# A change to a kernel

A Trainium2 kernel in Tile. Each change is traced through the code before it is run; then its result is given, and at the end why.

## The inputs

From the reference program:

~~~python
D_MODEL = 1024
BATCH = 1
SEQ = 256
DEPTH = 2
RMS_EPS = 1e-6
SSD_WIDTH = D_MODEL
SSD_HEAD_DIM = 64
SSD_HEADS = SSD_WIDTH // SSD_HEAD_DIM
SSD_GROUPS = 2
SSD_HEADS_PER_GROUP = SSD_HEADS // SSD_GROUPS
SSD_STATE = 64
SSD_CONV = 4
SSD_CHUNK = 128
SSD_CONV_DIM = SSD_WIDTH + 2 * SSD_GROUPS * SSD_STATE
GLA_HEADS = 8
GLA_VALUE_WIDTH = D_MODEL
GLA_KEY_WIDTH = D_MODEL // 2
GLA_HEAD_K = GLA_KEY_WIDTH // GLA_HEADS
GLA_HEAD_V = GLA_VALUE_WIDTH // GLA_HEADS
GLA_GATE_RANK = 16
GLA_GATE_NORMALIZER = 16.0
GLA_CHUNK = 64
EVEN_SPLITS = (SSD_WIDTH, SSD_CONV_DIM, SSD_HEADS, GLA_KEY_WIDTH, GLA_KEY_WIDTH, GLA_VALUE_WIDTH, GLA_GATE_RANK, GLA_VALUE_WIDTH)
EVEN_IN_WIDTH = sum(EVEN_SPLITS)
EVEN_MIX_WIDTH = SSD_WIDTH + GLA_VALUE_WIDTH
MOBA_HEADS = 16
MOBA_HEAD_DIM = 64
MOBA_WIDTH = MOBA_HEADS * MOBA_HEAD_DIM
MOBA_BLOCK = 256
MOBA_TOPK = 3
MOBA_Q_CHUNK = 32
ODD_IN_WIDTH = 4 * MOBA_WIDTH
N_EVEN = (DEPTH + 1) // 2
N_ODD = DEPTH // 2
def setup_inputs(seed: int = 0) -> dict:
    key = jax.random.key(seed)
    ks = jax.random.split(key, 20)
    nrm = jax.random.normal
    f32 = jnp.float32
    dt_init = jnp.exp(jax.random.uniform(ks[6], (N_EVEN, SSD_HEADS), f32, np.log(1e-3), np.log(1e-1)))
    return {
        'x': nrm(ks[0], (BATCH, SEQ, D_MODEL), f32),
        'even_norm': 1.0 + 0.02 * nrm(ks[1], (N_EVEN, D_MODEL), f32),
        'even_w_in': nrm(ks[2], (N_EVEN, D_MODEL, EVEN_IN_WIDTH), f32) * D_MODEL ** -0.5,
        'even_conv_w': nrm(ks[3], (N_EVEN, SSD_CONV, SSD_CONV_DIM), f32) * SSD_CONV ** -0.5,
        'even_conv_b': 0.02 * nrm(ks[4], (N_EVEN, SSD_CONV_DIM), f32),
        'even_a_log': jnp.log(jax.random.uniform(ks[5], (N_EVEN, SSD_HEADS), f32, 1.0, 16.0)),
        'even_dt_bias': dt_init + jnp.log(-jnp.expm1(-dt_init)),
        'even_d_skip': 1.0 + 0.1 * nrm(ks[7], (N_EVEN, SSD_HEADS), f32),
        'even_ssd_norm': 1.0 + 0.02 * nrm(ks[8], (N_EVEN, SSD_WIDTH), f32),
        'even_gate_w2': nrm(ks[9], (N_EVEN, GLA_GATE_RANK, GLA_KEY_WIDTH), f32) * GLA_GATE_RANK ** -0.5,
        'even_gate_b': 0.1 * nrm(ks[10], (N_EVEN, GLA_KEY_WIDTH), f32),
        'even_gla_norm': 1.0 + 0.02 * nrm(ks[11], (N_EVEN, GLA_HEAD_V), f32),
        'even_w_out': nrm(ks[12], (N_EVEN, EVEN_MIX_WIDTH, D_MODEL), f32) * EVEN_MIX_WIDTH ** -0.5,
        'odd_norm': 1.0 + 0.02 * nrm(ks[13], (N_ODD, D_MODEL), f32),
        'odd_w_in': nrm(ks[14], (N_ODD, D_MODEL, ODD_IN_WIDTH), f32) * D_MODEL ** -0.5,
        'odd_w_out': nrm(ks[15], (N_ODD, MOBA_WIDTH, D_MODEL), f32) * MOBA_WIDTH ** -0.5,
        'final_norm': 1.0 + 0.02 * nrm(ks[16], (D_MODEL,), f32),
    }
def setup_inputs(seed=0):
    import zlib
    import numpy as np
    out = dict(_drawn_inputs(seed))
    spreads = {}
    factors = {'even_conv_b': 4.038,
     'even_ssd_norm': 5.808,
     'even_gate_b': 3.917,
     'even_gla_norm': 7.981,
     'odd_norm': 8.0,
     'final_norm': 2.857}
    for name, (base, spread) in spreads.items():
        noise = np.random.default_rng([zlib.crc32(name.encode()), seed]).standard_normal(out[name].shape)
        drawn = base * np.exp(spread * noise) if base else spread * noise
        out[name] = jnp.asarray(drawn.astype(out[name].dtype))
    for name, factor in factors.items():
        out[name] = (out[name] * factor).astype(out[name].dtype)
    return out
~~~

## The kernel

This version passes the check below.

~~~python
import heapq
from contextlib import ExitStack
import numpy as np
import concourse.bass as bass
import concourse.tile as tile
from concourse import mybir
from concourse._compat import with_exitstack
F32 = mybir.dt.float32
F32R = mybir.dt.float32r
AF = mybir.ActivationFunctionType
ALU = mybir.AluOpType
AX = mybir.AxisListType
P = 128
T = 256
D = 1024
KB = D // P
EPS = 1e-6
NEG = -1e30
NW = 7
ORDER_B = (8, 9, 0, 10, 1, 11, 2, 12, 3, 13, 4, 14, 5, 15, 6, 16, 7, 17)
C_EN, C_SN, C_ON = 0, 8, 16
C_CW, C_CB, C_GB, C_DS, C_GN = 24, 64, 74, 78, 86
C_DTB, C_AL = 87, 103
C_N = 119
M_ID, M_TRI, M_MASK = 0, 128, 384
M_N = 768
@with_exitstack
def trunk(ctx, tc, xT_d, x_d, cst_d, mat_d, gw2_d, fn_d, wa_d, wb_d, wc_d, wv_d, wp_d, wf_d, out_d):
    nc = tc.nc
    V, S, G, TE = nc.vector, nc.scalar, nc.gpsimd, nc.tensor
    cpool = ctx.enter_context(tc.tile_pool(name="consts", bufs=1))
    wraw = ctx.enter_context(tc.tile_pool(name="wraw", bufs=4))
    whi = ctx.enter_context(tc.tile_pool(name="whi", bufs=NW))
    wlo = ctx.enter_context(tc.tile_pool(name="wlo", bufs=NW))
    big = ctx.enter_context(tc.tile_pool(name="big", bufs=1))
    tmp = ctx.enter_context(tc.tile_pool(name="tmp", bufs=2))
    sm = ctx.enter_context(tc.tile_pool(name="sm", bufs=2))
    psg = ctx.enter_context(tc.tile_pool(name="psg", bufs=4, space=bass.MemoryType.PSUM))
    psm = ctx.enter_context(tc.tile_pool(name="psm", bufs=4, space=bass.MemoryType.PSUM))
    ctx.enter_context(tc.manual_schedule(engines={mybir.EngineType.PE}))
    def pg(name):
        return psg.tile([P, 512], F32, name=name, tag="g")
    def pm(name):
        return psm.tile([P, 512], F32, name=name, tag="m")
    def fetch(src, kbs, cols, name):
        raw = wraw.tile([P, kbs, cols], F32, name="r_" + name, tag="raw")
        nc.sync.dma_start(raw, src)
        return raw
    def split(raw, kbs, cols, name):
        hi = whi.tile([P, kbs, cols], F32R, name="h_" + name, tag="hi")
        lo = wlo.tile([P, kbs, cols], F32R, name="l_" + name, tag="lo")
        S.activation(hi, raw, AF.Copy)
        V.tensor_sub(lo, raw, hi.bitcast(F32))
        return hi, lo
    pieces, index, got, raws = [], {}, [], []
    def plan(key, src, kbs, cols):
        index[key] = len(pieces)
        pieces.append((key, src, kbs, cols))
    def prefetch(end):
        for j in range(len(got), min(len(pieces), end)):
            k_, src, kbs, cols = pieces[j]
            name = "_".join(str(q_) for q_ in k_)
            if j >= len(raws):
                raws.append(fetch(src, kbs, cols, name))
            got.append(split(raws[j], kbs, cols, name))
    def need(key, oldest=None):
        i = index[key]
        prefetch(index[oldest or key] + NW)
        return got[i]
    def plan_tm(name, src):
        for q_ in range(4):
            plan((name, q_), src[:, 2 * q_:2 * q_ + 2, :], 2, src.shape[2])
    for k0, n_ in ((0, 1), (1, 1), (2, 2), (4, 2), (6, 2)):
        plan(("a0", k0), wa_d[0][:, k0:k0 + n_, :], n_, 416)
    for j in ORDER_B:
        plan(("b", j), wb_d[j], KB, P)
    for c in range(1, 5):
        plan_tm(f"a{c}", wa_d[c])
    for j in range(18, 26):
        plan(("b", j), wb_d[j], KB, P)
    for n in range(2):
        plan_tm(f"c1{n}", wc_d[n, 1])
    for n in range(2):
        plan_tm(f"c0{n}", wc_d[n, 0])
    for n in range(2):
        plan_tm(f"v{n}", wv_d[n])
    for j in range(24):
        plan(("p", j), wp_d[j], KB, P)
    for n in range(2):
        plan_tm(f"f{n}", wf_d[n])
    clock = {"now": 0.0, "seq": 0}
    waiting = []
    def spend(ns):
        clock["now"] += ns
    def spawn(gen, delay=0.0):
        clock["seq"] += 1
        heapq.heappush(waiting, (clock["now"] + delay, clock["seq"], gen))
    def step():
        _, _, gen = heapq.heappop(waiting)
        try:
            spawn(gen, next(gen))
        except StopIteration:
            pass
    def due():
        while waiting and waiting[0][0] <= clock["now"]:
            step()
    def drain():
        while waiting:
            clock["now"] = max(clock["now"], waiting[0][0])
            step()
    def mm(out, lhsT, rhs, start=True, stop=True):
        m, n = lhsT.shape[-1], 1
        for d_ in rhs.shape[1:]:
            n *= d_
        TE.matmul(out, lhsT, rhs, start=start, stop=stop)
        spend(max(m / 1.2, n / 2.4) if lhsT.dtype == F32R else 2 * max(m / 1.2, n / 1.2))
    def tr(out, in_):
        TE.transpose(out, in_, ident)
        spend(107)
    def mm3(ps, ahi, alo, bhi, blo, first, last):
        mm(ps, ahi, bhi, first, False)
        mm(ps, ahi, blo, False, False)
        mm(ps, alo, bhi, False, last)
        due()
    xT = big.tile([P, KB, T], F32, name="xT", tag="xT")
    cst = cpool.tile([P, C_N], F32, name="cst")
    mat = cpool.tile([P, M_N], F32, name="mat")
    gw2 = cpool.tile([16, 512], F32, name="gw2")
    nc.scalar.dma_start(cst, cst_d)
    j = 0
    for k0, n_ in ((0, 1), (1, 1), (2, 2), (4, 2), (6, 2)):
        nc.sync.dma_start(xT[:, k0:k0 + n_, :], xT_d[:, k0:k0 + n_, :])
        if j < 4:
            k_, src, kbs, cols = pieces[j]
            raws.append(fetch(src, kbs, cols, "_".join(str(q_) for q_ in k_)))
            j += 1
    ident = mat[:, M_ID:M_ID + P]
    tri = [mat[:, M_TRI + P * i:M_TRI + P * i + P] for i in range(2)]
    mask = mat[:, M_MASK:M_MASK + 3 * P]
    ones = cpool.tile([P, 1], F32, name="ones")
    mhalf = cpool.tile([P, 2], F32, name="mhalf")
    V.memset(ones, 1.0)
    V.memset(mhalf, -0.5)
    scanm = big.tile([P, 16, 64], F32, name="scanm", tag="s3")
    G.memset(scanm, 1.0)
    G.memset(scanm[:, :, 0:1], 0.0)
    hhi = big.tile([P, KB, T], F32R, name="hhi", tag="hhi")
    hlo = big.tile([P, KB, T], F32R, name="hlo", tag="hlo")
    xsq = big.tile([P, KB, T], F32, name="xsq", tag="y")
    for kb in range(KB):
        en = cst[:, C_EN + kb:C_EN + kb + 1]
        V.tensor_scalar(hhi[:, kb, :], xT[:, kb, :], en, None, op0=ALU.mult)
        V.scalar_tensor_tensor(hlo[:, kb, :], xT[:, kb, :], en, hhi[:, kb, :].bitcast(F32),
                               op0=ALU.mult, op1=ALU.subtract)
    prefetch(1)
    prefetch(2)
    for k4 in range(4):
        S.activation(xsq[:, 2 * k4:2 * k4 + 2, :], xT[:, 2 * k4:2 * k4 + 2, :], AF.Square)
    for w in (4, 2, 1):
        G.tensor_tensor(xsq[:, 0:w, :], xsq[:, 0:w, :], xsq[:, w:2 * w, :], op=ALU.add)
    def rms_from_sum(ss, n, width, name):
        v = sm.tile([P, n], F32, name=name + "_v", tag=name + "_v")
        r = sm.tile([P, n], F32, name=name, tag=name)
        V.tensor_scalar(v, ss, 1.0 / width, EPS, op0=ALU.mult, op1=ALU.add)
        G.tensor_tensor(r, v, mhalf[:, 0:n], op=ALU.pow)
        return r
    def colsum(sq, name):
        ps = pm(name)
        for tt in range(2):
            mm(ps[:, tt:tt + 1], sq[:, tt * P:tt * P + P], ones)
        return ps
    def row_bcast(cols, name):
        ps = pm(name)
        for tt, c in enumerate(cols):
            tr(ps[:, tt * P:tt * P + P], c.to_broadcast([P, P]))
        return ps
    rb = cpool.tile([P, T], F32, name="rb")
    rhalf = cpool.tile([P, 2], F32, name="rhalf")
    env = {}
    v = big.tile([P, 2, D], F32, name="v", tag="v")
    gs = big.tile([P, 2, D], F32, name="gs", tag="gs")
    dtr = sm.tile([P, 2, 16], F32, name="dtr", tag="dtr", bufs=1)
    glr = sm.tile([P, 2, 16], F32, name="glr", tag="glr", bufs=1)
    def tm_evac(c, tt, ps):
        r = env["rcol"][:, tt:tt + 1]
        lo, hi = c * 416 - 32, c * 416 + 416 - 32
        if c == 0:
            V.scalar_tensor_tensor(dtr[:, tt, :], ps[:, 0:16], r, cst[:, C_DTB:C_DTB + 16], op0=ALU.mult, op1=ALU.add)
            V.tensor_scalar(glr[:, tt, :], ps[:, 16:32], r, None, op0=ALU.mult)
        vlo, vhi = max(lo, 0), min(hi, D)
        if vhi > vlo:
            S.activation(v[:, tt, vlo:vhi], ps[:, vlo - lo:vhi - lo], AF.Copy, scale=r)
        glo, ghi = max(lo - D, 0), hi - D
        if ghi > glo:
            n = ghi - glo
            th = tmp.tile([P, 416], F32, name=f"gth{c}_{tt}", tag="t2")
            src = ps[:, glo + D - lo:ghi + D - lo]
            S.activation(th[:, 0:n], src, AF.Tanh, scale=rhalf[:, tt:tt + 1])
            V.scalar_tensor_tensor(gs[:, tt, glo:ghi], th[:, 0:n], 1.0, src, op0=ALU.add, op1=ALU.mult)
    def gemm_tm(name, hi8, lo8, cols, outs, cuts=((0, 2), (2, 2), (4, 2), (6, 2))):
        for q_, (k0, n_) in enumerate(cuts):
            hi, lo = need((name, k0 if name == "a0" else q_))
            for tt in range(2):
                for j in range(n_):
                    kb = k0 + j
                    mm3(outs[tt][:, 0:cols], hi8[:, kb, tt * P:tt * P + P], lo8[:, kb, tt * P:tt * P + P],
                        hi[:, j, :], lo[:, j, :], kb == 0, kb == KB - 1)
    def gemm_a(c):
        ps = [pg(f"pa{c}_{tt}") for tt in range(2)]
        cuts = ((0, 1), (1, 1), (2, 2), (4, 2), (6, 2)) if c == 0 else ((0, 2), (2, 2), (4, 2), (6, 2))
        gemm_tm(f"a{c}", hhi, hlo, 416, ps, cuts)
        return ps
    def gemm_fm(key, hi8, lo8, name):
        hi, lo = need(key)
        ps = pg(name)
        for kb in range(KB):
            mm3(ps[:, 0:T], hi[:, kb, :], lo[:, kb, :], hi8[:, kb, :], lo8[:, kb, :], kb == 0, kb == KB - 1)
        return ps[:, 0:T]
    def gemm_b(blk):
        return gemm_fm(("b", blk), hhi, hlo, f"pb{blk}")
    def st(name):
        return sm.tile([P, 2, 16], F32, name=name, tag=name, bufs=1)
    na, se, sd, s1, s2, sp, mx, dt, dta = (st(n) for n in ("na", "se", "sd", "s1", "s2", "sp", "mx", "dt", "dta"))
    cwh = cpool.tile([P, 50], F32, name="cwh")
    ea = cpool.tile([P, 16], F32, name="ea")
    acs = st("acs")
    nacs = st("nacs")
    glT = cpool.tile([16, T], F32, name="glT")
    gab = big.tile([P, 4, T], F32, name="gab", tag="s0")
    gmn = big.tile([P, 4, T], F32, name="gmn", tag="s1")
    gcs = big.tile([P, 16, 64], F32, name="gcs", tag="s2")
    flat = lambda a: a.rearrange("p a b -> p (a b)")
    def co_first(ps):
        env["rcol"] = rcol = rms_from_sum(colsum(xsq[:, 0, :], "ss1")[:, 0:2], 2, D, "rcol")
        V.tensor_scalar(rhalf, rcol, 0.5, None, op0=ALU.mult)
        V.tensor_scalar(cwh, cst[:, C_CW:C_CW + 50], 0.5, None, op0=ALU.mult)
        S.activation(ea, cst[:, C_AL:C_AL + 16], AF.Exp)
        for tt in range(2):
            tm_evac(0, tt, ps[tt])
        yield 1600
        S.activation(rb, row_bcast([rcol[:, tt:tt + 1] for tt in range(2)], "rbp")[:, 0:T], AF.Copy)
        env["rb"] = True
        V.scalar_tensor_tensor(na, dtr, -1.0, dtr, op0=ALU.mult, op1=ALU.min)
        S.activation(se, na, AF.Exp)
        V.tensor_scalar(sd, se, 2.0, None, op0=ALU.add)
        V.reciprocal(sd, sd)
        V.tensor_tensor(s1, se, sd, op=ALU.mult)
        V.tensor_tensor(s2, s1, s1, op=ALU.mult)
        V.tensor_scalar(sp, s2, 1.0 / 17, None, op0=ALU.mult)
        for q_ in (15, 13, 11, 9, 7, 5, 3):
            V.scalar_tensor_tensor(sp, sp, 1.0 / q_, s2, op0=ALU.add, op1=ALU.mult)
        V.scalar_tensor_tensor(sp, sp, 1.0, s1, op0=ALU.add, op1=ALU.mult)
        V.tensor_scalar(mx, dtr, 0.0, None, op0=ALU.max)
        V.scalar_tensor_tensor(dt, sp, 2.0, mx, op0=ALU.mult, op1=ALU.add)
        V.scalar_tensor_tensor(dta, dt, -1.0, ea[:, None, :].to_broadcast([P, 2, 16]), op0=ALU.mult, op1=ALU.mult)
        yield 1500
        gtp = pm("gtp")
        for tt in range(2):
            tr(gtp[0:16, tt * P:tt * P + P], glr[:, tt, :])
        V.tensor_copy(glT, gtp[0:16, 0:T])
        yield 4500
        acp = pm("acp")
        for tt in range(2):
            mm(acp[:, 16 * tt:16 * tt + 16], tri[tt], dta[:, tt, :])
        V.tensor_copy(acs, acp[:, 0:32].rearrange("p (a b) -> p a b", a=2))
        for b2 in range(2):
            lg = pm(f"lg{b2}")
            for j in range(2):
                b = 2 * b2 + j
                mm(lg[:, j * T:j * T + T], gw2[:, b * P:b * P + P], glT)
            for j in range(2):
                b = 2 * b2 + j
                gbc = cst[:, C_GB + b:C_GB + b + 1]
                S.activation(gab[:, b, :], lg[:, j * T:j * T + T], AF.Abs, bias=gbc)
                V.tensor_scalar(gmn[:, b, :], lg[:, j * T:j * T + T], gbc, 0.0, op0=ALU.add, op1=ALU.min)
            yield 2500
        S.activation(gab, gab, AF.Exp, scale=-1.0)
        S.activation(gab, gab, AF.Ln, bias=1.0)
        yield 3000
        V.tensor_sub(gmn, gmn, gab)
        V.tensor_tensor_scan(flat(gcs), flat(scanm), flat(gmn), 0.0, op0=ALU.mult, op1=ALU.add)
    xs = big.tile([P, KB, T], F32, name="xs", tag="xT")
    bc = big.tile([P, 2, T], F32, name="bc", tag="bc")
    pads = []
    for i in range(2):
        pd = cpool.tile([P, T + 4], F32, name=f"pad{i}")
        G.memset(pd[:, 0:4], 0.0)
        pads.append(pd)
    def conv_block(blk, ps):
        pd = pads[blk % 2]
        V.tensor_tensor(pd[:, 4:4 + T], ps, rb, op=ALU.mult)
        u = tmp.tile([P, T], F32, name=f"cu{blk}", tag="t1a")
        w = lambda i: cwh[:, 4 * blk + i:4 * blk + i + 1]
        S.activation(u, pd[:, 4:4 + T], AF.Identity, scale=w(3), bias=cwh[:, 40 + blk:41 + blk])
        for i in range(3):
            V.scalar_tensor_tensor(u, pd[:, 1 + i:1 + i + T], w(i), u, op0=ALU.mult, op1=ALU.add)
        th = tmp.tile([P, T], F32, name=f"cth{blk}", tag="t1b")
        S.activation(th, u, AF.Tanh)
        dst = xs[:, blk, :] if blk < 8 else bc[:, blk - 8, :]
        V.scalar_tensor_tensor(dst, th, 1.0, u, op0=ALU.add, op1=ALU.mult)
    cbT = []
    y = big.tile([P, KB, T], F32, name="y", tag="y")
    def co_cb():
        yield 4000
        for g in range(2):
            r = slice(64 * g, 64 * g + 64)
            ps = pm(f"cb{g}")
            mm(ps[:, 0:T], bc[r, 0, 0:P], bc[r, 1, :])
            mm(ps[:, T:T + P], bc[r, 0, P:T], bc[r, 1, P:T])
            sb = big.tile([P, 3 * P], F32, name=f"cbT{g}", tag=f"cbT{g}")
            S.activation(sb, ps[:, 0:3 * P], AF.Copy)
            cbT.append(sb)
    def co_pair(blk):
        yield 4000
        tp = pm(f"xtp{blk}")
        for tt in range(2):
            tr(tp[:, tt * P:tt * P + P], xs[:, blk, tt * P:tt * P + P])
        xdt = tmp.tile([P, 2, 2, 64], F32, name=f"xdt{blk}", tag="t1c")
        V.tensor_tensor(xdt, tp[:, 0:T].rearrange("p (a b c) -> p a b c", a=2, b=2),
                        dt[:, :, 2 * blk:2 * blk + 2][:, :, :, None].to_broadcast([P, 2, 2, 64]), op=ALU.mult)
        e = tmp.tile([P, 2, 3, P], F32, name=f"e{blk}", tag="t3")
        for j in range(2):
            h = 2 * blk + j
            ab = row_bcast([acs[:, tt, h:h + 1] for tt in range(2)], f"ab{h}")
            S.activation(e[:, j, 0:2, :].rearrange("p a b -> p (a b)"), ab[:, 0:T], AF.Relu, scale=-1.0,
                         bias=acs[:, 0, h:h + 1])
            S.activation(e[:, j, 2, :], ab[:, P:T], AF.Relu, scale=-1.0, bias=acs[:, 1, h:h + 1])
        ef = e.rearrange("p a b c -> p (a b c)")
        S.activation(ef, ef, AF.Exp, scale=-1.0)
        for j in range(2):
            G.affine_select(out=e[:, j, 0:3:2, :], in_=e[:, j, 0:3:2, :], pattern=[[0, 2], [1, P]],
                            compare_op=ALU.is_ge, fill=0.0, base=0, channel_multiplier=-1)
        V.tensor_tensor(e, e, cbT[blk // 4].rearrange("p (a b) -> p a b", a=3)[:, None, :, :].to_broadcast([P, 2, 3, P]),
                        op=ALU.mult)
        yield 7000
        yp = pm(f"yp{blk}")
        for j in range(2):
            r = slice(64 * j, 64 * j + 64)
            mm(yp[r, 0:T], xdt[:, 0, j, :], e[:, j, 0:2, :].rearrange("p a b -> p (a b)"), True, False)
            mm(yp[r, P:T], xdt[:, 1, j, :], e[:, j, 2, :], False, True)
        V.scalar_tensor_tensor(y[:, blk, :], xs[:, blk, :], cst[:, C_DS + blk:C_DS + blk + 1], yp[:, 0:T],
                               op0=ALU.mult, op1=ALU.add)
    q = big.tile([P, 4, T], F32, name="q", tag="obhi")
    k = big.tile([P, 4, T], F32, name="k", tag="oblo")
    f3 = lambda a: a.rearrange("p a (c d) -> p (a c) d", d=64)
    qf, kf = f3(q), f3(k)
    full = [P, 16, 64]
    def gla_decays():
        e1 = big.tile([P, 16, 64], F32, name="e1", tag="s0")
        e2 = big.tile([P, 16, 64], F32, name="e2", tag="s1")
        e3 = big.tile([P, 16, 64], F32, name="e3", tag="s3")
        e4 = big.tile([P, 16, 64], F32, name="e4", tag="s4")
        dl = cpool.tile([P, 4, 4], F32, name="dl")
        V.tensor_tensor(e2, gcs, gcs[:, :, 32:33].to_broadcast(full), op=ALU.subtract)
        V.tensor_tensor(e4, gcs[:, :, 63:64].to_broadcast(full), gcs, op=ALU.subtract)
        S.activation(e1, e2, AF.Exp, scale=1.0 / 16)
        S.activation(e2, e2, AF.Exp, scale=-1.0 / 16)
        S.activation(e3, gcs, AF.Exp, scale=1.0 / 16)
        S.activation(e4, e4, AF.Exp, scale=1.0 / 16)
        S.activation(dl.rearrange("p a b -> p (a b)"), gcs[:, :, 63], AF.Exp, scale=1.0 / 16)
        env["gla"] = (e1, e2, e3, e4, dl)
    def gla_qk():
        e1, e2, e3, e4, dl = env["gla"]
        V.scalar_tensor_tensor(e1, qf, 0.125, e1, op0=ALU.mult, op1=ALU.mult)
        V.scalar_tensor_tensor(e3, qf, 0.125, e3, op0=ALU.mult, op1=ALU.mult)
        V.tensor_tensor(e2, kf, e2, op=ALU.mult)
        V.tensor_tensor(e4, kf, e4, op=ALU.mult)
        qs = big.tile([P, 4, 2, 64], F32, name="qs", tag="qs")
        ks = big.tile([P, 4, 2, 64], F32, name="ks", tag="ks")
        e3v = e3.rearrange("p (a c) d -> p a c d", a=4)
        e4v = e4.rearrange("p (a c) d -> p a c d", a=4)
        G.tensor_copy(qs[:, :, 0, :], e3v[:, :, 2, :])
        V.tensor_tensor(qs[:, :, 1, :], e3v[:, :, 3, :], dl[:, :, 2:3].to_broadcast([P, 4, 64]), op=ALU.mult)
        V.tensor_tensor(ks[:, :, 0, :], e4v[:, :, 0, :], dl[:, :, 1:2].to_broadcast([P, 4, 64]), op=ALU.mult)
        G.tensor_copy(ks[:, :, 1, :], e4v[:, :, 1, :])
        env["qs"], env["ks"] = qs, ks
    def co_gla_head(h):
        e1, e2, e3, e4, dl = env["gla"]
        qs, ks = env["qs"], env["ks"]
        b, r = h // 2, slice(64 * (h % 2), 64 * (h % 2) + 64)
        sp_ = pm(f"gs{h}")
        blkv = lambda a, c0, n: a[r, 4 * b + c0:4 * b + c0 + n, :].rearrange("p a b -> p (a b)")
        mm(sp_[:, 0:P], blkv(e2, 0, 2), blkv(e1, 0, 2))
        mm(sp_[:, P:2 * P], ks[r, b, :, :].rearrange("p a b -> p (a b)"), qs[r, b, :, :].rearrange("p a b -> p (a b)"))
        mm(sp_[:, 2 * P:3 * P], blkv(e2, 2, 2), blkv(e1, 2, 2))
        for i in range(2):
            mm(sp_[0:64, 384 + 64 * i:448 + 64 * i], e4[r, 4 * b + 2 * i, :], e3[r, 4 * b + 2 * i + 1, :])
        sT = tmp.tile([P, 3, P], F32, name=f"sT{h}", tag="t1d")
        S.activation(sT.rearrange("p a b -> p (a b)"), sp_[:, 0:3 * P], AF.Copy)
        G.affine_select(out=sT[:, 0:3:2, :], in_=sT[:, 0:3:2, :], pattern=[[0, 2], [1, P]],
                        compare_op=ALU.is_ge, fill=0.0, base=0, channel_multiplier=-1)
        V.tensor_copy(sT[0:64, 0:3:2, 64:P], sp_[0:64, 384:512].rearrange("p (a b) -> p a b", a=2))
        yield 3500
        op = pm(f"go{h}")
        vc = slice(P * h, P * h + P)
        mm(op[:, 0:P], sT[:, 0, :], v[:, 0, vc])
        mm(op[:, P:T], sT[:, 1, :], v[:, 0, vc], True, False)
        mm(op[:, P:T], sT[:, 2, :], v[:, 1, vc], False, True)
        sq = tmp.tile([P, T], F32, name=f"osq{h}", tag="t1e")
        ss = sm.tile([P, 2], F32, name=f"oss{h}", tag="oss")
        for tt in range(2):
            S.activation(sq[:, tt * P:tt * P + P], op[:, tt * P:tt * P + P], AF.Square, accum_out=ss[:, tt:tt + 1])
        rr = rms_from_sum(ss, 2, P, f"rr{h % 2}")
        V.tensor_tensor(rr, rr, rhalf, op=ALU.mult)
        ob = tmp.tile([P, T], F32, name=f"ob{h}", tag="t1f")
        for tt in range(2):
            V.scalar_tensor_tensor(ob[:, tt * P:tt * P + P], op[:, tt * P:tt * P + P], rr[:, tt:tt + 1],
                                   gs[:, tt, vc], op0=ALU.mult, op1=ALU.mult)
        yield 4500
        tp = pm(f"obt{h}")
        for tt in range(2):
            tr(tp[:, tt * P:tt * P + P], ob[:, tt * P:tt * P + P])
        obhi, oblo = env["ob"]
        gn = cst[:, C_GN:C_GN + 1]
        S.activation(obhi[:, h, :], tp[:, 0:T], AF.Copy, scale=gn)
        V.scalar_tensor_tensor(oblo[:, h, :], tp[:, 0:T], gn, obhi[:, h, :].bitcast(F32),
                               op0=ALU.mult, op1=ALU.subtract)
    def co_gla(heads):
        for h in heads:
            spawn(co_gla_head(h))
            yield 3400
    ps = gemm_a(0)
    nc.sync.dma_start(mat, mat_d)
    nc.sync.dma_start(gw2, gw2_d)
    spawn(co_first(ps))
    due()
    for blk in ORDER_B:
        ps = gemm_b(blk)
        if blk < 10:
            conv_block(blk, ps)
            if blk < 8:
                spawn(co_pair(blk))
            elif blk == 9:
                spawn(co_cb())
        else:
            V.tensor_tensor((q if blk < 14 else k)[:, (blk - 10) % 4, :], ps, rb, op=ALU.mult)
            if blk == 16:
                gla_decays()
    gla_qk()
    env["ob"] = (big.tile([P, KB, T], F32R, name="obhi", tag="obhi"), big.tile([P, KB, T], F32R, name="oblo", tag="oblo"))
    for c in range(1, 5):
        ps = gemm_a(c)
        for tt in range(2):
            tm_evac(c, tt, ps[tt])
        hs = {2: (0,), 3: (1, 2, 3), 4: (4, 5, 6, 7)}.get(c, ())
        spawn(co_gla(hs), 800)
    x1 = big.tile([P, 2, D], F32, name="x1", tag="xT")
    nc.scalar.dma_start(x1, x_d)
    ylate = {}
    acc = cpool.tile([P, T], F32, name="yacc")
    def gate_block(b, ps):
        u = tmp.tile([P, T], F32, name=f"zu{b}", tag="t1a")
        V.scalar_tensor_tensor(u, ps, 0.5, rb, op0=ALU.mult, op1=ALU.mult)
        th = tmp.tile([P, T], F32, name=f"zth{b}", tag="t1b")
        S.activation(th, u, AF.Tanh)
        V.scalar_tensor_tensor(th, th, 1.0, u, op0=ALU.add, op1=ALU.mult)
        V.tensor_tensor(y[:, b, :], y[:, b, :], th, op=ALU.mult)
        sq = tmp.tile([P, T], F32, name=f"ysq{b}", tag="t1g")
        S.activation(sq, y[:, b, :], AF.Square)
        if b == 0:
            G.tensor_copy(acc, sq)
        else:
            G.tensor_tensor(acc, acc, sq, op=ALU.add)
    for b in range(KB):
        gate_block(b, gemm_b(18 + b))
    drain()
    obhi, oblo = env["ob"]
    yhi = big.tile([P, KB, T], F32R, name="yhi", tag="v")
    ylo = big.tile([P, KB, T], F32R, name="ylo", tag="gs")
    for b in range(KB):
        sn = cst[:, C_SN + b:C_SN + b + 1]
        S.activation(yhi[:, b, :], y[:, b, :], AF.Copy, scale=sn)
        V.scalar_tensor_tensor(ylo[:, b, :], y[:, b, :], sn, yhi[:, b, :].bitcast(F32),
                               op0=ALU.mult, op1=ALU.subtract)
    def co_r2():
        yield 5000
        env["r2"] = rms_from_sum(colsum(acc, "ss2")[:, 0:2], 2, D, "r2")
    spawn(co_r2())
    for n in range(2):
        ps = [pg(f"pc1_{n}_{tt}") for tt in range(2)]
        gemm_tm(f"c1{n}", obhi, oblo, 512, ps)
        cs = slice(512 * n, 512 * n + 512)
        for tt in range(2):
            V.tensor_tensor(x1[:, tt, cs], x1[:, tt, cs], ps[tt], op=ALU.add)
    def part(ps, name, hi8, lo8, tt, kbs, oldest=None):
        for kb in kbs:
            hi, lo = need((name, kb // 2), oldest)
            mm3(ps, hi8[:, kb, tt * P:tt * P + P], lo8[:, kb, tt * P:tt * P + P], hi[:, kb % 2, :], lo[:, kb % 2, :],
                kb == 0, kb == KB - 1)
    def gemm_tt(name, hi8, lo8, tag):
        for tt in range(2):
            ps = pg(f"{tag}{tt}")
            part(ps, name, hi8, lo8, tt, range(KB), (name, 0) if tt == 0 else None)
            yield tt, ps
    ssn = sm.tile([P, 2, 2], F32, name="ssn", tag="ssn", bufs=1)
    h1hi = big.tile([P, KB, T], F32R, name="h1hi", tag="hhi")
    h1lo = big.tile([P, KB, T], F32R, name="h1lo", tag="hlo")
    def co_norm(tt):
        s = sm.tile([P, 1], F32, name=f"sn{tt}", tag="sn")
        V.tensor_tensor(s, ssn[:, tt, 0:1], ssn[:, tt, 1:2], op=ALU.add)
        r = rms_from_sum(s, 1, D, f"rn{tt}")
        hn = big.tile([P, D], F32, name=f"hn{tt}", tag=f"s{tt}")
        V.tensor_scalar(hn, x1[:, tt, :], r, None, op0=ALU.mult)
        yield 3600
        for g in range(2):
            tp = pm(f"htp{tt}{g}")
            for j in range(4):
                tr(tp[:, j * P:j * P + P], hn[:, (4 * g + j) * P:(4 * g + j) * P + P])
            for j in range(4):
                kb = 4 * g + j
                on = cst[:, C_ON + kb:C_ON + kb + 1]
                S.activation(h1hi[:, kb, tt * P:tt * P + P], tp[:, j * P:j * P + P], AF.Copy, scale=on)
                V.scalar_tensor_tensor(h1lo[:, kb, tt * P:tt * P + P], tp[:, j * P:j * P + P], on,
                                       h1hi[:, kb, tt * P:tt * P + P].bitcast(F32), op0=ALU.mult, op1=ALU.subtract)
    for n in range(2):
        cs = slice(512 * n, 512 * n + 512)
        for tt, ps in gemm_tt(f"c0{n}", yhi, ylo, f"pc0{n}"):
            r2 = env["r2"]
            V.scalar_tensor_tensor(x1[:, tt, cs], ps, r2[:, tt:tt + 1], x1[:, tt, cs], op0=ALU.mult, op1=ALU.add)
            jk = tmp.tile([P, 512], F32, name=f"j{n}{tt}", tag="t2")
            S.activation(jk, x1[:, tt, cs], AF.Square, accum_out=ssn[:, tt, n:n + 1])
            if n == 1:
                spawn(co_norm(tt))
                due()
    va = big.tile([P, 2, D], F32, name="va", tag="y")
    for n in range(2):
        for tt, ps in gemm_tt(f"v{n}", h1hi, h1lo, f"pv{n}"):
            if n == 0 and tt == 0:
                drain()
            S.activation(va[:, tt, 512 * n:512 * n + 512], ps, AF.Copy)
    oghi = big.tile([P, KB, T], F32R, name="oghi", tag="obhi")
    oglo = big.tile([P, KB, T], F32R, name="oglo", tag="oblo")
    def co_attn(pr, qt, kt, ops, j, delay):
        yield delay
        h = 2 * pr + j
        r = slice(64 * j, 64 * j + 64)
        sp_ = pm(f"as{h}")
        mm(sp_[:, 0:P], qt[r, 0:P], kt[r, 0:P])
        mm(sp_[:, P:3 * P], qt[r, P:T], kt[r, :])
        pt = tmp.tile([P, 3 * P], F32, name=f"pt{h}", tag="t1d")
        nm = sm.tile([P, 2], F32, name=f"nm{h}", tag="nm")
        sme = sm.tile([P, 2], F32, name=f"sme{h}", tag="sme")
        halves = ((0, slice(0, P)), (1, slice(P, 3 * P)))
        for tt, cs in halves:
            V.tensor_tensor_reduce(out=pt[:, cs], in0=sp_[:, cs], in1=mask[:, cs], scale=-0.125, scalar=3e38,
                                   op0=ALU.add, op1=ALU.min, accum_out=nm[:, tt:tt + 1])
            S.activation(pt[:, cs], pt[:, cs], AF.Exp, scale=-1.0, bias=nm[:, tt:tt + 1], accum_out=sme[:, tt:tt + 1])
        V.reciprocal(sme, sme)
        for tt, cs in halves:
            V.tensor_scalar(pt[:, cs], pt[:, cs], sme[:, tt:tt + 1], None, op0=ALU.mult)
        yield 3300
        tp = pm(f"ptp{h}")
        for i in range(3):
            tr(tp[:, i * P:i * P + P], pt[:, i * P:i * P + P])
        pT = tmp.tile([P, 3 * P], F32, name=f"pT{h}", tag="t3")
        S.activation(pT, tp[:, 0:3 * P], AF.Copy)
        yield 1300
        hc = slice(64 * h, 64 * h + 64)
        mm(ops[r, 0:T], va[:, 0, hc], pT[:, 0:T], True, False)
        mm(ops[r, P:T], va[:, 1, hc], pT[:, T:3 * P], False, True)
        env[("o", h)] = True
    def co_gate(pr, ops, delay):
        yield delay
        while ("o", 2 * pr) not in env or ("o", 2 * pr + 1) not in env or ("z", pr) not in env:
            yield 300
        og = tmp.tile([P, T], F32, name=f"og{pr}", tag="t1f")
        V.scalar_tensor_tensor(og, ops[:, 0:T], 0.5, env[("z", pr)], op0=ALU.mult, op1=ALU.mult)
        S.activation(oghi[:, pr, :], og, AF.Copy)
        V.tensor_sub(oglo[:, pr, :], og, oghi[:, pr, :].bitcast(F32))
        env[("og", pr)] = True
    for pr in range(8):
        qk = []
        for i in range(2):
            ps = gemm_fm(("p", 3 * pr + i), h1hi, h1lo, f"pp{pr}_{i}")
            t_ = tmp.tile([P, T], F32, name=f"qk{pr}_{i}", tag=("t1a", "t1c")[i])
            S.activation(t_, ps, AF.Copy)
            qk.append(t_)
        ops = pm(f"ao{pr}")
        for j in range(2):
            spawn(co_attn(pr, *qk, ops, j, 700 + 1000 * j))
        spawn(co_gate(pr, ops, 6000))
        ps = gemm_fm(("p", 3 * pr + 2), h1hi, h1lo, f"pp{pr}_2")
        th = tmp.tile([P, T], F32, name=f"mth{pr}", tag="t1b")
        S.activation(th, ps, AF.Tanh, scale=0.5)
        zs = tmp.tile([P, T], F32, name=f"zs{pr}", tag="t1e")
        V.scalar_tensor_tensor(zs, th, 1.0, ps, op0=ALU.add, op1=ALU.mult)
        env[("z", pr)] = zs
    fnb = big.tile([P, D], F32, name="fnb", tag="s2")
    nc.scalar.dma_start(fnb, fn_d.to_broadcast([P, D]))
    ssf = sm.tile([P, 2, 2], F32, name="ssf", tag="ssf", bufs=1)
    def add_res(n, tt, ps):
        cs = slice(512 * n, 512 * n + 512)
        V.tensor_tensor(x1[:, tt, cs], x1[:, tt, cs], ps, op=ALU.add)
        jk = tmp.tile([P, 512], F32, name=f"jf{n}{tt}", tag="t2")
        S.activation(jk, x1[:, tt, cs], AF.Square, accum_out=ssf[:, tt, n:n + 1])
    def finish(tt):
        s = sm.tile([P, 1], F32, name=f"sf{tt}", tag="sn")
        V.tensor_tensor(s, ssf[:, tt, 0:1], ssf[:, tt, 1:2], op=ALU.add)
        r = rms_from_sum(s, 1, D, f"rf{tt}")
        for n in range(2):
            cs = slice(512 * n, 512 * n + 512)
            o = tmp.tile([P, 512], F32, name=f"o{tt}{n}", tag="t2")
            V.scalar_tensor_tensor(o, x1[:, tt, cs], r, fnb[:, cs], op0=ALU.mult, op1=ALU.mult)
            nc.sync.dma_start(out_d[tt * P:tt * P + P, cs], o)
    pf = {(n, tt): pg(f"pf{n}_{tt}") for n in range(2) for tt in range(2)}
    lead = range(KB - 1)
    part(pf[0, 0], "f0", oghi, oglo, 0, lead, ("f0", 0))
    part(pf[0, 1], "f0", oghi, oglo, 1, lead)
    part(pf[1, 0], "f1", oghi, oglo, 0, lead, ("f0", 3))
    drain()
    for n in range(2):
        part(pf[n, 0], f"f{n}", oghi, oglo, 0, (KB - 1,), ("f0", 3))
        add_res(n, 0, pf[n, 0])
    part(pf[0, 1], "f0", oghi, oglo, 1, (KB - 1,), ("f0", 3))
    add_res(0, 1, pf[0, 1])
    finish(0)
    part(pf[1, 1], "f1", oghi, oglo, 1, range(KB))
    add_res(1, 1, pf[1, 1])
    finish(1)
def _pack(inp):
    f = np.float32
    a = {n: np.asarray(v) for n, v in inp.items()}
    kp = lambda w: np.ascontiguousarray(w.reshape(-1, P, w.shape[-1]).transpose(1, 0, 2))
    col = lambda w: w.reshape(-1, P).T
    x = a["x"][0]
    wi = a["even_w_in"][0]
    z, xbc, dtw, qw, kw, vw, gl, gw = np.split(wi, np.cumsum([1024, 1280, 16, 512, 512, 1024, 16]), axis=1)
    tile_cols = lambda w, c: np.ascontiguousarray(kp(w).reshape(P, KB, -1, c).transpose(2, 0, 1, 3))
    def tile_kc(w):
        m = w.reshape(-1, KB, P, 2, 512).transpose(3, 0, 2, 1, 4)
        return np.ascontiguousarray(m)
    cst = np.zeros((P, C_N), f)
    cst[:, C_EN:C_EN + 8] = col(a["even_norm"][0])
    cst[:, C_SN:C_SN + 8] = col(a["even_ssd_norm"][0])
    cst[:, C_ON:C_ON + 8] = col(a["odd_norm"][0])
    cst[:, C_CW:C_CW + 40] = a["even_conv_w"][0].reshape(4, 10, P).transpose(2, 1, 0).reshape(P, 40)
    cst[:, C_CB:C_CB + 10] = col(a["even_conv_b"][0])
    cst[:, C_GB:C_GB + 4] = col(a["even_gate_b"][0])
    cst[:, C_DS:C_DS + 8] = col(np.repeat(a["even_d_skip"][0], 64))
    cst[:, C_GN] = a["even_gla_norm"][0]
    cst[:, C_DTB:C_DTB + 16] = a["even_dt_bias"][0][None, :]
    cst[:, C_AL:C_AL + 16] = a["even_a_log"][0][None, :]
    i = np.arange(P)
    mat = np.zeros((P, M_N), f)
    mat[:, M_ID:M_ID + P] = np.eye(P, dtype=f)
    mat[:, M_TRI:M_TRI + P] = -(i[:, None] > i[None, :]).astype(f)
    mat[:, M_TRI + P:M_TRI + 2 * P] = (i[:, None] <= i[None, :]).astype(f)
    low = np.where(i[None, :] <= i[:, None], 0.0, NEG).astype(f)
    mat[:, M_MASK:M_MASK + P] = low
    mat[:, M_MASK + 2 * P:M_MASK + 3 * P] = low
    wo = a["odd_w_in"][0]
    qo, ko, vo, zo = (wo[:, 1024 * j:1024 * j + 1024] for j in range(4))
    pair = np.concatenate([w.reshape(D, 8, 1, P) for w in (qo, ko, zo)], axis=2).reshape(D, 8 * 384)
    return {
        "xT": kp(np.ascontiguousarray(x.T)),
        "x": np.ascontiguousarray(x.reshape(2, P, D).transpose(1, 0, 2)),
        "cst": cst,
        "mat": mat,
        "gw2": np.ascontiguousarray(a["even_gate_w2"][0]),
        "fn": a["final_norm"].reshape(1, D),
        "wa": tile_cols(np.concatenate([dtw, gl, vw, gw], axis=1), 416),
        "wb": tile_cols(np.concatenate([xbc, qw, kw, z], axis=1), P),
        "wc": tile_kc(a["even_w_out"][0]),
        "wv": tile_kc(vo)[:, 0],
        "wp": tile_cols(pair, P),
        "wf": tile_kc(a["odd_w_out"][0])[:, 0],
    }
_ORDER = ["xT", "x", "cst", "mat", "gw2", "fn", "wa", "wb", "wc", "wv", "wp", "wf"]
def kernel(**inputs):
    import concourse.bacc as bacc
    from concourse.bass_utils import run_bass_kernel_spmd
    arrays = {"in_" + n: v for n, v in _pack(inputs).items()}
    nc = bacc.Bacc("TRN2", target_bir_lowering=False, num_devices=1)
    args = [nc.dram_tensor("in_" + n, arrays["in_" + n].shape, F32, kind="ExternalInput").ap() for n in _ORDER]
    args.append(nc.dram_tensor("out", (T, D), F32, kind="ExternalOutput").ap())
    with tile.TileContext(nc) as tc:
        trunk(tc, *args)
    r = run_bass_kernel_spmd(nc, [arrays], core_ids=[0])
    return r.results[0]["out"].reshape(1, T, D)
~~~

## The check

Each version is built for the chip and then run in the instruction-level simulator with its race detector on. The run must end, and the outputs must be finite and agree with the reference within bounds. A version can fail by a data race, a semaphore race, a deadlock, NaN or inf, wrong values, a read of memory that it has not written, or a refusal by the build. The simulator fills memory that was never written with NaN and refuses most reads of bytes that still belong to an earlier tile. Tile gives a tile its slot at its first write; tiles of one tag take their slots in the order in which the code first writes them, while other ready work may be reordered; a deadlock over slots is found when the kernel is built.

## Change 1, to the kernel above

~~~diff
--- before.py
+++ after.py
@@ -237,7 +237,7 @@
         S.activation(ea, cst[:, C_AL:C_AL + 16], AF.Exp)
         for tt in range(2):
             tm_evac(0, tt, ps[tt])
-        yield 1600
+        yield 3600
         S.activation(rb, row_bcast([rcol[:, tt:tt + 1] for tt in range(2)], "rbp")[:, 0:T], AF.Copy)
         env["rb"] = True
         V.scalar_tensor_tensor(na, dtr, -1.0, dtr, op0=ALU.mult, op1=ALU.min)
@@ -258,7 +258,7 @@
         for tt in range(2):
             tr(gtp[0:16, tt * P:tt * P + P], glr[:, tt, :])
         V.tensor_copy(glT, gtp[0:16, 0:T])
-        yield 4500
+        yield 7000
         acp = pm("acp")
         for tt in range(2):
             mm(acp[:, 16 * tt:16 * tt + 16], tri[tt], dta[:, tt, :])
@@ -301,7 +301,7 @@
     cbT = []
     y = big.tile([P, KB, T], F32, name="y", tag="y")
     def co_cb():
-        yield 4000
+        yield 8000
         for g in range(2):
             r = slice(64 * g, 64 * g + 64)
             ps = pm(f"cb{g}")
@@ -311,7 +311,7 @@
             S.activation(sb, ps[:, 0:3 * P], AF.Copy)
             cbT.append(sb)
     def co_pair(blk):
-        yield 4000
+        yield 9000
         tp = pm(f"xtp{blk}")
         for tt in range(2):
             tr(tp[:, tt * P:tt * P + P], xs[:, blk, tt * P:tt * P + P])
@@ -473,7 +473,7 @@
         V.scalar_tensor_tensor(ylo[:, b, :], y[:, b, :], sn, yhi[:, b, :].bitcast(F32),
                                op0=ALU.mult, op1=ALU.subtract)
     def co_r2():
-        yield 5000
+        yield 10000
         env["r2"] = rms_from_sum(colsum(acc, "ss2")[:, 0:2], 2, D, "r2")
     spawn(co_r2())
     for n in range(2):
~~~

### Trace

1. The diff, hunk by hunk.
 - `co_first`: first `yield 1600` becomes 3600, ahead of the write of `rb` (cpool tile [128, 256]).
 - `co_first`: `yield 4500` becomes 7000, ahead of `acp`, `acs`, `lg`, `gab`, `gmn`, `gcs`.
 - `co_cb`: 4000 becomes 8000, ahead of PSUM tag "m" and the `cbT` list.
 - `co_pair`: 4000 becomes 9000, ahead of `xtp`, `xdt`, `e`, `y`.
 - `co_r2`: 5000 becomes 10000, ahead of `env["r2"]`.
 No shape, tag or operand changes. The yields are trace-time delays on `clock["now"]`, so they move the place in program order at which instructions are written.

2. The clock. `mm` spends `max(m / 1.2, n / 2.4)` for F32R. In `gemm_fm`, m = 128 and n = 256, so 106.7 ns each; 8 kb times 3 gives 24 matmuls, 2560 ns a block. `gemm_a` with n = 416 spends 173.3 times 48, 8320 ns. `due()` runs after every `mm3`, but nothing flushes the heap between blocks.

3. First hunk. Question: is `rb` still written before its first reader? Let t0 be the clock after `gemm_a(0)`. `spawn(co_first(ps))` and `due()` run the first segment at t0. It calls `colsum`: two fp32 matmuls with m = 128, n = 1, each 2 × 106.7 = 213 ns, so now = t0 + 427. `spawn(gen, next(gen))` evaluates `next(gen)` first, then adds the clock: the second segment is due at t0 + 427 + 3600 = t0 + 4027.

4. The loop's first trip has blk = 8. `gemm_b(8)` moves the clock from t0 + 427 to t0 + 2987. The heap holds only `co_first`, due at t0 + 4027, so no `due()` in this block steps it. Next, `conv_block(8, ps)` emits `V.tensor_tensor(pd[:, 4:4 + T], ps, rb, op=ALU.mult)`. The only write of `rb` is `S.activation(rb, row_bcast(...)...)` in the second segment, not yet emitted. With 1600 the due time was t0 + 2027, inside block 8, which is why the earlier version had the write first.

5. When does the write come? In block 9 the clock passes t0 + 4027 after ten more matmuls, so at the `due()` ending the fourth `mm3` (twelve matmuls), `rb` is written. That is behind `conv_block(8)`. Could dependency tracking turn the read around? Dependencies follow the traced access order: the read of `rb` comes before any write, so the later write can only be a write-after-read. `rb = cpool.tile(...)` does not write; no memset covers it; a tile gets its slot only at its first write. The vector read of 256 columns on 128 partitions therefore names bytes that nobody has written. This does not close; it is certain on any schedule.

6. Second hunk. `acs` is due near t0 + 4027 + 213 + 1500 + 213 + 7000, about t0 + 13.0 µs, plus nested steps. Pair 0 is spawned after the third block, about t0 + 8.7 µs, and starts 9000 later, about t0 + 17.7 µs. `acs` and `dt` exist by then. `gcs` needs two more 2500 waits and 3000, about t0 + 23 µs; `gla_decays` runs after sixteen blocks, beyond t0 + 41 µs. The order holds.

7. Third and fourth hunks. `co_cb` is spawned after block 9, near t0 + 5.8 µs, and fills `cbT` near t0 + 14 µs, ahead of pair 0's use at about 17.7 µs. Pair 7 is spawned after the seventeenth block and needs 16 µs in all; four `gemm_a` calls spend 33 µs before `gate_block` reads `y`. That closes for the last pair.

8. Fifth hunk. `co_r2` is spawned after `drain()`. Each `c1` gemm spends 48 matmuls × 213.3, 10240 ns, so two spend 20480. `env["r2"]` is set at about 10000, before the `c0` loop reads it. No KeyError follows.

9. Weighing. Four longer delays still leave each producer ahead of its reader. The first does not: 4027 exceeds 2987, so `conv_block(8)` reads `rb` before its write. NaN downstream is another face of it, but the read of unwritten bytes is met first. The forecast is a failure by reading memory never written.

Verdict before the run: it reads memory that it has not written, or goes out of bounds (chance of passing: 3 in 100).

### Result

The version read memory that it had not written, or went out of bounds.

~~~text
RuntimeError: Attempt to read data for sbuf tensor rb_143 (id: 24) accessed memory that's uninitialized
~~~

## Trying a fix

Steps 3 to 5 found it: the message's `rb_143` is `rb`, read by `conv_block(8)` at t0 + 2987 before the segment due at t0 + 4027 writes it. A repair through this yield needs t0 + 427 plus the yield at or below t0 + 2987, so at most 2560.

~~~diff
--- before.py
+++ after.py
@@ -238,5 +238,5 @@
         for tt in range(2):
             tm_evac(0, tt, ps[tt])
-        yield 3600
+        yield 2400
         S.activation(rb, row_bcast([rcol[:, tt:tt + 1] for tt in range(2)], "rbp")[:, 0:T], AF.Copy)
         env["rb"] = True
~~~

With 2400 the segment is due at t0 + 2827, so the `due()` after block 8's last `mm3`, at t0 + 2987, writes `rb` before `conv_block(8)`. The margin is 160 ns of trace clock. `acs` then comes near t0 + 12 µs and `cbT` near 14, before pair 0 near 17.7; no slot count changes. The other four longer delays stay, and a second fault hidden behind the first looks unlikely. Chance of passing: 95 in 100.

The patched version passed the check.

The run confirms that the 2400 delay and the four other longer delays pass together; the patched version was not run on a chip. The patch cures the fault by placing the write of `rb` ahead of its reader. It gives up 1200 of the 2000 added to the first delay and leaves a margin of 160. Calling `step()` before `conv_block` until `env["rb"]` is set would be another place to mend, untried.

## Why change 1 failed

The deciding rule is Tile's, not a line of the kernel: dependencies follow traced order, so a later write cannot feed an earlier read. Before the change the shorter first delay in `co_first` fell due inside block 8, and that alone protected the reader.

The fault would reach a chip too: the emitted order makes the vector engine multiply by whatever bytes lay there, and that product goes into `bc`.

The trace in hindsight. Steps 3 to 5 decided it, and their numbers recount, as do 8320, 10240 and the twelve matmuls into block 9 after which `rb` is written.

Step 6 is slightly off in "about t0 + 8.7 µs" and "about t0 + 17.7 µs". Three blocks plus four transposes give 427 + 7680 + 428, about t0 + 8.5 µs. `co_pair(0)` takes its 9000 yield only at the next `due()`, about t0 + 8.9 µs, so it starts near t0 + 17.9 µs; step 7 and the text of the fix repeat the 17.7. The sum for `acs` leaves out the waits for a `due()`: the segment due at t0 + 4027 runs at t0 + 4267, and the next one, due at t0 + 5981, runs at t0 + 6081, so `acs` falls due near t0 + 13.3 µs and `gcs` moves later with it. `acs` still comes before pair 0, and `gcs` before `gla_decays`. Step 8's "about 10000" leaves out the same thing: `co_r2` takes its delay at the first `due()`, 640 after its spawn, so it is due at 10640 and runs at 10880, still inside the 20480 of the two `c1` gemms.

The result settles that the unwritten read is met before any NaN complaint. The failing run stopped short of testing the other four delays; the patched version keeps them and passed.

To carry over. When a change lengthens a trace-time delay ahead of a tile's first write, add up the clock to the `due()` that emits that write and to the first reader, in whatever code emits it; if the reader is emitted first, it reads unwritten bytes.
